# A change to a kernel

A Trainium2 kernel in raw Bass. Each change is traced through the code before it is run; then its result is given, and at the end why.

## The inputs

From the reference program:

~~~python
D_MODEL = 1024
BATCH = 1
SEQ = 256
DEPTH = 2
CHUNK = 64
D_HEAD = 64
QBLOCK = 128
ROPE_THETA = 10000.0
EPS = 1e-6
A_HEADS = 4
A_DV = 2 * D_HEAD
B_HEADS = 8
B_LOOKBACK = 8
B_BAND = (B_LOOKBACK + 1) * CHUNK
B_MAX_REL = 256
B_REL_SIZE = CHUNK + B_MAX_REL
C_HEADS = 4
C_DV = 2 * D_HEAD
N_BRANCH = 3
D_FF = 2816
A_QK = A_HEADS * 2 * D_HEAD
A_V = A_HEADS * A_DV
B_QKV = B_HEADS * D_HEAD
C_QK = C_HEADS * D_HEAD
C_V = C_HEADS * C_DV
SPLITS = (A_QK, A_QK, A_V, B_QKV, B_QKV, B_QKV, C_QK, C_QK, C_V, C_V, N_BRANCH * D_MODEL)
IN_COLS = sum(SPLITS)
DEPTH_2 = 1
GRID_W = 64
CTX_LEN = 256
D_MIX = D_MODEL
F_WIDTH = D_MIX // 4
N_FGROUPS = 4
FGROUP_DIM = F_WIDTH // N_FGROUPS
SSD_WIDTH = D_MIX - F_WIDTH
SSD_HEAD_DIM = 64
SSD_HEADS = SSD_WIDTH // SSD_HEAD_DIM
SSD_GROUPS = 4
HEADS_PER_GROUP = SSD_HEADS // SSD_GROUPS
D_STATE = 128
BC_WIDTH = SSD_GROUPS * D_STATE
CONV_DIM = SSD_WIDTH + 2 * BC_WIDTH
D_CONV = 7
CHUNK_2 = 128
XBC_OFF = F_WIDTH + SSD_WIDTH
def setup_inputs(seed=0):
    out = dict(first_inputs(seed))
    for name, value in second_inputs(seed + 1).items():
        if name != "x":
            out[name + "_2"] = value
    return out
def setup_inputs(seed=0):
    import zlib
    import numpy as np
    out = dict(_drawn_inputs(seed))
    spreads = {}
    factors = {'ffn1_norm': 3.332,
     'a_q_norm': 4.504,
     'a_k_norm': 4.52,
     'a_lambda_q1': 4.159,
     'a_subln': 4.328,
     'b_q_norm': 8.0,
     'b_k_norm': 8.0,
     'c_out_norm': 16.975,
     'ffn2_norm': 4.953,
     'b_ada_2': 13.679,
     'g_post_mix_2': 23.712,
     'g_post_ffn_2': 23.832,
     'conv_b_2': 46.529,
     'd_skip_2': 46.222,
     'g_ssd_2': 23.336,
     'a_lambda_q2': 3.685,
     'b_rel_bias': 3.731,
     'ctx_2': 8.0,
     'c_ctx_2': 7.156,
     'g_pre_mix_2': 7.481,
     'g_pre_ffn_2': 6.224,
     'a_log_2': 3.793}
    for name, (base, spread) in spreads.items():
        noise = np.random.default_rng([zlib.crc32(name.encode()), seed]).standard_normal(out[name].shape)
        drawn = base * np.exp(spread * noise) if base else spread * noise
        out[name] = __import__('jax').numpy.asarray(drawn.astype(out[name].dtype))
    for name, factor in factors.items():
        out[name] = (out[name] * factor).astype(out[name].dtype)
    return out
~~~

## The kernel

This version passes the check below. Parts that the changes do not touch are left out, as marked.

~~~python
import math
from contextlib import ExitStack
import numpy as np
import concourse.bass as bass
from concourse import mybir
F32 = mybir.dt.float32
F32R = mybir.dt.float32r
ALU = mybir.AluOpType
ACT = mybir.ActivationFunctionType
AX = mybir.AxisListType
P = 128
D = 1024
KT = D // P
S = 256
# ... lines 15 to 17 left out
FC = DFF // P
FI = FC // 2
# ... lines 20 to 27 left out
NGATE = 12
# ... lines 29 to 31 left out
LAYER_SLABS = FFN20 + FFN_SLABS
# ... lines 33 to 44 left out
def ada_of(f, i):
    return ADA_FFN * f + i - 2 if f < N_ADA // ADA_FFN and 2 <= i < 2 + ADA_FFN else None
ORDER = (("dt", 0), ("conv", 0), ("uz", 0), ("uz", 1), ("conv", 1), ("conv", 2), ("conv", 3), ("conv", 4), ("conv", 5),
# ... lines 48 to 50 left out
N_CTX = 6
# ... lines 52 to 55 left out
    after = {}
# ... lines 57 to 80 left out
    def done(self, ins):
        self.n += 1
        ins.then_inc(self.sem, 1)
        self.eng.wait_ge(self.sem, self.n)
# ... lines 85 to 100 left out
ROW = 64
NH = 12
NG = 4
XC = 6
# ... lines 105 to 109 left out
RB = 258
def build_program(nc, t):
# ... lines 112 to 132 left out
    ident = sb("ident", [P, P])
    ones = sb("ones", [P, P])
# ... lines 135 to 137 left out
    sel = sb("sel", [P, 32])
# ... lines 139 to 153 left out
    g0 = operand_base()
# ... lines 155 to 169 left out
    score0 = at("score0", [P, 8, P], F32, t0 + 4096)
    sq = at("sq", [P, KT, S], F32, t0)
    for first in (hhi0, g0, a0, c0, t0, base[0]):
# ... lines 173 to 177 left out
    pT = sb("pT", [P, 16, P])
# ... lines 179 to 186 left out
    m_hi = at("m_hi", [P, KT, S], F32R, hhi0)
# ... lines 188 to 268 left out
    ps = ctx.enter_context(nc.psum_tensor("ps", [P, 8, 512], F32))
    ps_flat = ps[:, :, :].rearrange("p b n -> p (b n)")
# ... lines 271 to 281 left out
    x_ready = sem("x_ready")
# ... lines 283 to 288 left out
    gate_scaled, gate_evac, sig_ready, hid_ready, hid_hi_ready, hid_lo_ready = (
        sem(n) for n in ("gate_scaled", "gate_evac", "sig_ready", "hid_ready", "hid_hi_ready", "hid_lo_ready"))
# ... lines 291 to 294 left out
    att_free = sem("att_free")
    gsig_scaled, gsig_done = sem("gsig_scaled"), sem("gsig_done")
# ... lines 297 to 303 left out
    br_evac = sem("br_evac")
# ... lines 305 to 309 left out
    mods_evac, mods_summed, rows_evac = sem("mods_evac"), sem("mods_summed"), sem("rows_evac")
# ... lines 311 to 315 left out
    cdt_done, csums_done, h0_ready = (
        sem(n) for n in ("cdt_done", "csums_done", "h0_ready"))
# ... lines 318 to 336 left out
    NATT = 17
    TA, SA1, SA0, TB, WA, PVA, SB1, SB0, TC, WB1, PVB1, WB0, PVB0, SC, PVC, TYAB, TYC = range(NATT)
# ... lines 339 to 351 left out
    def _(sp):
# ... lines 353 to 364 left out
        for l in range(DEPTH):
            first = l * LAYER_SLABS
            for pos in range(LAYER_SLABS):
# ... lines 368 to 373 left out
                if l == 0 and pos == FFN20 + 8:
                    for dst, src in ((ctxT, "ctx"), (pc, "pc")):
                        sp.dma_start(dst.ap(), t[src]).then_inc(ctx_landed, 16)
                if l == DEPTH - 1 and pos == FFN20 + 8:
                    sp.wait_ge(m_ready, 2 * DEPTH)
                    for dst, src in ((dft_tok, "dft_tok"), (dft_chan, "dft_chan"), (tri, "tri")):
                        sp.dma_start(dst.ap(), t[src]).then_inc(tables_landed, 16)
# ... lines 381 to 388 left out
    def _(pool):
        step = Steps(pool, pool_step)
        def cut_lo(g):
            slot = PLACE[g] % NS
            pool.wait_ge(hi_done[slot], SPLITS[g])
            for c in (slice(0, SLAB // 2), slice(SLAB // 2, SLAB)):
                ins = pool.tensor_tensor(wlo[:, slot, c], raw[:, slot, c], whi[:, slot, c].bitcast(F32), ALU.subtract)
            ins.then_inc(lo_done[slot], 1)
# ... lines 397 to 429 left out
        for j in range(N_CTX):
# ... lines 431 to 433 left out
            for h in range(2):
                c = 2 * j + h
                if 1 <= c <= 10:
                    cols = slice(h * S, (h + 1) * S)
                    dst = cxs_t[:, c - 1, :] if c <= XC else cb_t[:, c - 1 - XC, :]
# ... lines 439 to 451 left out
        for p in range(5, WOUT20):
            for j in (2 * (p - 5), 2 * (p - 5) + 1):
                pool.wait_ge(conv_sig, j + 1)
                dst = xs_t[:, j, :] if j < XC else b_t[:, j - XC, :] if j < 10 else c_t[:, j - 10, :]
                pool.tensor_tensor(dst, pre[:, j % 3, :], cex[:, j % 3, :], ALU.mult).then_inc(conv_silu, 1)
# ... lines 457 to 485 left out
    def _(act):
        step = Steps(act, act_step)
        def cut_hi(g):
            if N_SLABS <= g < CTX0:
                return
            slot = PLACE[g] % NS
            act.wait_ge(landed[slot], 16 * (PLACE[g] // NS + 1))
            act.activation(whi[:, slot, :], raw[:, slot, :], ACT.Copy).then_inc(hi_done[slot], 1)
        def split_piece(n, j):
            if n == 0:
                act.wait_ge(x_landed[j], 16)
            else:
                act.wait_ge(x_ready, 4 * (n - 1) + j + 1)
# ... lines 499 to 507 left out
        def ada_evacuate(a, bank):
            ada_used(act, a)
            at_least(act, mods_summed, a)
            act.activation(ada_rows[:, :], ps[:, bank, 0:256], ACT.Copy).then_inc(rows_evac, 1)
# ... lines 512 to 521 left out
        def ffn(g0, f):
            def gate_sigmoid(i):
                act.wait_ge(gate_scaled, f * FI + i + 1)
                sigmoid(t_exp[:, :]).then_inc(sig_ready, 1)
            def hidden_hi(i):
                act.wait_ge(hid_ready, f * FI + i + 1)
                if i >= 2:
                    slab_used(act, g0 + down_at(i - 2))
                act.activation(hid_hi[i % 2][:, :, :], t_hid[:, :], ACT.Copy).then_inc(hid_hi_ready, 1)
            def ctx_half(j):
                return slice(S if j == 0 else 0, S if j == N_CTX - 1 else 2 * S)
            def ctx_conv(i):
                bank = 6 - 2 * (i % 2)
# ... lines 535 to 537 left out
                if j is not None:
                    cols = slice(0, S if j == N_CTX - 1 else 2 * S)
                    slab_used(act, CTX0 + j)
                    at_least(act, cconv_low, j - 1)
                    if j == 2:
                        act.wait_ge(cdt_done, 1)
                    act.activation(cpre[:, j % 2, cols], ps[:, bank, cols], ACT.Copy).then_inc(cpre_evac, 1)
# ... lines 545 to 554 left out
                if i == 8:
                    act.wait_ge(csums_done, 1)
                    act.activation(tail_c, ps[:, bank, 0:48], ACT.Exp).then_inc(tail_ready, 1)
            def ctx_tokens(i):
                bank = 6 - 2 * (i % 2)
# ... lines 560 to 563 left out
                for h in range(2):
                    c = 2 * j + h
                    if 1 <= c <= 10:
                        q = c - 1 if c <= XC else c - 1 - XC
# ... lines 568 to 573 stand in the diff
                act.wait_ge(cmod_ready, 1)
                slab_used(act, g0 - 1)
# ... lines 576 to 582 stand in the diff
                    ada_evacuate(ada_of(f, i), 6 - 2 * (i % 2))
                gate_sigmoid(i)
                if f == 2 and i == 1:
# ... lines 586 to 590 left out
                cut_hi(g0 + 3 * i + 3)
# ... lines 592 to 594 left out
                cut_hi(g0 + 3 * i + 4)
                if i < FI - 1:
                    cut_hi(g0 + 3 * i + 5)
        act.wait_ge(gains_landed, 16)
        act.dma_start(cvec[:, :], t["cvec"]).then_inc(cvec_landed, 16)
        act.dma_start(ones[:, :], t["ones"]).then_inc(ones_landed, 16)
        for dst, src in ((ident, "ident"), (rope_cos, "rope_cos"),
                         (rope_sin, "rope_sin"), (decay, "decay")):
            act.dma_start(dst.ap(), t[src]).then_inc(const_landed, 16)
# ... lines 604 to 608 left out
        for l in range(DEPTH):
# ... lines 610 to 639 left out
            def head_squares(qk, dst, g):
                act.wait_ge(proj_evac, NGRP * l + g)
                act.activation(dst, qk[:, :, :, :].rearrange("p t c n -> p (t c n)"), ACT.Square).then_inc(head_sq, 1)
            def small_rsqrt(k, width):
                act.wait_ge(stats_ready, 4 * l + k + 1)
# ... lines 645 to 653 stand in the diff
                    ins = act.activation(score[:, h, :], score[:, h, :], ACT.Exp,
                                         bias=small[:, 128 + 8 * k + h:129 + 8 * k + h],
                                         accum_out=small[:, 160 + 8 * k + h:161 + 8 * k + h])
                ins.then_inc(exps_ready, 1)
            def gate_exp(k):
                act.wait_ge(gsig_scaled, NGATE * l + k + 1)
# ... lines 660 to 668 left out
            small_rsqrt(0, 32)
            group(2)
            cut_hi(m + 8)
            cut_hi(m + 9)
            group(3)
# ... lines 674 to 683 stand in the diff
            cut_hi(m + 15)
            exps(0, score1)
            group(6)
            cut_hi(m + 16)
            cut_hi(m + 17)
            exps(1, score0)
            group(7)
            evacuate(TB, qkT[:, :, :], 2048)
# ... lines 692 to 694 left out
            evacuate(WA, pT[:, 0:12, :], 1536)
            cut_hi(m + 20)
            cut_hi(m + 21)
            evacuate(PVA, y_a[:, :, :], 1024)
# ... lines 699 to 703 left out
            evacuate(TC, qkT[:, 0:4, :], 1024)
            cut_hi(m + 24)
            exps(3, score0)
            small_rsqrt(2, 8)
# ... lines 708 to 710 left out
            evacuate(WB1, pT[:, :, :], 2048)
            cut_hi(m + 26)
            gate_exp(4)
# ... lines 714 to 720 stand in the diff
            cut_hi(m + 29)
            gate_exp(7)
            cut_hi(m + 30)
            evacuate(PVC, y_c[:, :, :], 1024)
            gate_exp(8)
            small_rsqrt(3, 8)
            cut_hi(m + 31)
            act.wait_ge(att_full, l * NATT + TYAB + 1)
            act.activation(yT_hi[:, 0:8, :], ps_flat[:, 2048:4096], ACT.Copy).then_inc(yT_hi_ready, 1)
# ... lines 730 to 737 left out
            act.activation(yT_hi[:, 8:12, :], ps_flat[:, 2048:3072], ACT.Copy).then_inc(yT_hi_ready, 1)
            cut_hi(m + 36)
            cut_hi(m + 37)
            for half in range(2):
                act.wait_ge(m_ready, 2 * l + half + 1)
                act.activation(m_hi[:, 4 * half:4 * half + 4, :], merged[:, 4 * half:4 * half + 4, :],
                               ACT.Copy).then_inc(m_hi_ready, 1)
                cut_hi(m + 38 + half)
# ... lines 746 to 762 left out
        for j in range(4):
            act.wait_ge(x_ready, 4 * NF3 - 3 + j)
# ... lines 765 to 793 left out
        def tokens(q):
            act.wait_ge(tok_done, q + 1)
            dst = xs_tok[:, :, 2 * q * P:(2 * q + 2) * P] if q < 3 else b_tok[:, :, 2 * (q - 3) * P:(2 * q - 4) * P]
            act.activation(dst.rearrange("p t (c n) -> p c t n", n=P), ps[:, 6, :].rearrange("p (c t n) -> p c t n", t=ST, n=P),
                           ACT.Copy).then_inc(tok_ready, 1)
# ... lines 799 to 805 left out
        for c, (kind, j) in enumerate(ORDER):
            if c == 6:
                act.wait_ge(dft1_done, 1)
                act.activation(w1[:, :, :], ps_flat[:, 2048:3072], ACT.Copy).then_inc(w1_ready, 1)
# ... lines 810 to 816 left out
            if kind == "dt":
                wait_chunk(act, c)
                act.activation(dtT[0:24, :], ps[0:24, c % 4, 0:S], ACT.Copy).then_inc(dtT_ready, 1)
# ... lines 820 to 827 left out
            else:
                wait_chunk(act, c)
                dst = u_t[:, j, :] if j < 2 else z_t[:, j - 2, :]
                act.activation(dst, ps[:, c % 4, 0:S], ACT.Copy).then_inc(uz_evac, 1)
            if c == 7:
                act.wait_ge(dft2_done, 1)
                act.activation(u_t[:, :, :], ps[:, 6, :], ACT.Copy).then_inc(dft_ready, 1)
# ... lines 835 to 843 left out
        act.activation(hhi[:, 0:2, :], u_t[:, :, :], ACT.Copy).then_inc(ycat_hi_ready, 1)
# ... lines 845 to 848 left out
        for j in range(1, 4):
            act.wait_ge(y_normed, j)
            act.activation(hhi[:, 2 * j:2 * j + 2, :], z_t[:, 2 * j - 2:2 * j, :], ACT.Copy).then_inc(ycat_hi_ready, 1)
# ... lines 852 to 876 left out
    def _(pe):
# ... lines 878 to 881 left out
        def ada(a, bank):
# ... lines 883 to 886 left out
            for j in range(2):
                for kk in range(4):
                    k = 4 * j + kk
                    ins = pe.matmul(ps[32 * kk:32 * kk + 32, bank, 0:256], c_pad[:, k, :], raw[:, slot, k * 256:(k + 1) * 256],
                                    start=(j == 0), stop=(j == 1), tile_position=(0, 32 * kk))
            ins.then_inc(used[slot], 1)
        def ada_sum(a, bank):
            pe.wait_ge(rows_evac, a + 1)
            cols = ada_rows[:, :].rearrange("p (m s n) -> p m s n", m=2, s=4)
            for q in range(4):
# ... lines 897 to 902 stand in the diff
            w_hi, w_lo = (w[:, slot, b * P:(b + 1) * P] for w in (whi, wlo))
            pe.matmul(out, w_hi, hi, start=start, stop=False, skip_group_check=skip)
            pe.matmul(out, w_lo, hi, start=False, stop=False, skip_group_check=skip)
            return pe.matmul(out, w_hi, lo, start=False, stop=stop, skip_group_check=skip)
        def token_sums(n, token_major):
            bank = 6 if token_major else 7
# ... lines 909 to 911 left out
            for k in range(2):
                ins = pe.matmul(ps[:, bank, 0:S], ones[:, :], sq[:, k, :], start=(k == 0), stop=(k == 1))
            if token_major:
                for tt in range(ST):
                    for k in range(2):
                        ins = pe.matmul(ps[:, bank, S + tt:S + tt + 1], sq[:, k, tt * P:(tt + 1) * P],
                                        ones[:, 0:1], start=(k == 0), stop=(k == 1))
            ins.then_inc(ssum_done, 1)
        def ffn(g0, f, n, h_hi, h_lo):
            def chunk(g, bank):
                slot = weights(g)
                for c in range(2):
                    for k in range(KT):
                        ins = block3(ps[:, bank, c * S:(c + 1) * S], slot, c * KT + k, h_hi[:, k, :],
                                     h_lo[:, k, :], start=(k == 0), stop=(k == KT - 1))
                ins.then_inc(used[slot], 1)
            def down(i):
                slot = weights(g0 + down_at(i))
                pe.wait_ge(hid_lo_ready, f * FI + i + 1)
# ... lines 931 to 937 left out
            def ctx_first(i):
                bank = 6 - 2 * (i % 2)
                j = ctx_of(f, i)
                if j is not None:
# ... lines 942 to 944 left out
                    for c in range(1 if j == N_CTX - 1 else 2):
                        for k in range(KT):
                            ins = block3(ps[:, bank, c * S:(c + 1) * S], slot, c * KT + k, hhi[:, k, :], hlo[:, k, :],
                                         start=(k == 0), stop=(k == KT - 1))
                    ins.then_inc(used[slot], 1)
                if i == 8:
# ... lines 951 to 953 left out
                    sums = (((GT, dAc[0][:, f_]), (ones[:, :], dAc[1][:, f_])), ((LT, dAc[0][:, b_]),),
                            ((GT, dAc[1][:, f_]),), ((LT, dAc[1][:, b_]), (ones[:, :], dAc[0][:, b_])))
                    for q, terms in enumerate(sums):
                        for t_, (lhs, rhs) in enumerate(terms):
                            ins = pe.matmul(ps[:, bank, 12 * q:12 * q + 12], lhs, rhs, start=(t_ == 0), stop=(t_ == len(terms) - 1))
                    ins.then_inc(csums_done, 1)
            def ctx_second(i):
                bank = 6 - 2 * (i % 2)
                if i == 3:
                    pe.wait_ge(cpre_evac, 2)
# ... lines 964 to 970 stand in the diff
                    if i == 8:
                        pe.wait_ge(tail_ready, 1)
                    pe.wait_ge(cconv_silu, j + 1)
                    for h in range(2):
                        c = 2 * j + h
                        if 1 <= c <= 10:
                            src = cxs_t[:, c - 1, :] if c <= XC else cb_t[:, c - 1 - XC, :]
                            for tt in range(ST):
                                ins = pe.transpose(ps[:, bank, h * S + tt * P:h * S + (tt + 1) * P],
                                                   src[:, tt * P:(tt + 1) * P], ident[:, :])
                    ins.then_inc(ctok_done, 1)
            def ctx_evacuated(i):
                if ctx_of(f, i) is not None:
# ... lines 984 to 988 left out
            at_least(pe, gate_evac, f * FI)
            at_least(pe, hid_ready, f * FI)
            for j in range(4):
                pe.wait_ge(h_lo_ready, 4 * n + j + 1)
                for half in range(2):
                    slot = weights(g0 + half) if j == 0 else PLACE[g0 + half] % NS
                    for c in range(2):
                        for k in (2 * j, 2 * j + 1):
                            ins = block3(ps[:, 4 + half, c * S:(c + 1) * S], slot, c * KT + k, h_hi[:, k, :], h_lo[:, k, :],
# ... lines 998 to 1000 left out
            if f == 2:
                pe.wait_ge(csq_ready, 1)
                for k in range(2):
                    ins = pe.matmul(ps[:, 7, S:2 * S], ones[:, :], csq[:, k, :], start=(k == 0), stop=(k == 1))
# ... lines 1005 to 1022 stand in the diff
                if i >= 2:
                    pe.wait_ge(hid_ready, f * FI + i - 1)
                elif n < NF3:
                    pe.wait_ge(var_ready, n + 1)
# ... lines 1027 to 1034 stand in the diff
            slot = weights(g0 + down_at(FI - 1))
            pe.wait_ge(hid_lo_ready, f * FI + FI)
            hi, lo = hid_hi[(FI - 1) % 2], hid_lo[(FI - 1) % 2]
            for m in range(KT):
                for k in range(2):
                    ins = block3(ps[:, m // 2, (m % 2) * S:(m % 2 + 1) * S], slot, k * KT + m,
# ... lines 1041 to 1044 left out
        for l in range(DEPTH):
# ... lines 1046 to 1048 left out
            def group(g):
                if g >= 2:
                    pe.wait_ge(proj_evac, NGRP * l + g - 1)
                for half in range(2):
                    slot = weights(m + PROJ0 + 2 * g + half)
                    for kk in range(4):
                        k = 4 * half + kk
# ... lines 1056 to 1063 left out
                            ins = pe.matmul(out, h_lo, w_hi, start=False, stop=(k == KT - 1))
                    ins.then_inc(used[slot], 1)
                if g == 0:
# ... lines 1067 to 1075 stand in the diff
                for j in range(4):
                    for par in range(2):
                        rows = slice(64 * par, 64 * par + 64)
                        c = 2048 + (4 * par + j) * width
# ... lines 1080 to 1092 stand in the diff
                                     h1lo[:, kk, :], start=(kk == 0), stop=(kk == KT - 1))
                ins.then_inc(used[slot], 1)
            def q_and_k(qk, heads_per_tile_cols):
                return [qk[:, tt, part, c * P:(c + 1) * P] for part in range(2)
                        for c in range(heads_per_tile_cols) for tt in range(ST)]
            def values(h):
                cols = slice(h * P, (h + 1) * P)
                pe.matmul(ps[:, 5, cols], pT[:, 3 * h, :], vA[:, 0, cols], start=True, stop=False)
                pe.matmul(ps[:, 5, cols], pT[:, 3 * h + 1, :], vA[:, 1, cols], start=False, stop=True)
                return pe.matmul(ps[:, 4, cols], pT[:, 3 * h + 2, :], vA[:, 0, cols], start=True, stop=True)
# ... lines 1103 to 1109 left out
            stage(TA)
# ... lines 1111 to 1113 left out
            stage(SA1)
            scores(SA1, S)
            group(6)
            stage(SA0)
            scores(SA0, P)
            group(7)
            stage(TB)
# ... lines 1121 to 1123 left out
            stage(WA)
            pe.wait_ge(w_ready, l + 1)
            transposes(WA, [src for h in range(AH)
                            for src in (score1[:, h, 0:P], score1[:, h, P:S], score0[:, h, :])])
            gate_slab(0)
            stage(PVA)
# ... lines 1130 to 1132 left out
            stage(SB1)
            scores(SB1, S)
            gate_slab(1)
            stage(SB0)
            scores(SB0, P)
            gate_slab(2)
# ... lines 1139 to 1145 stand in the diff
            transposes(WB1, [score1[:, p, kt * P:(kt + 1) * P] for p in range(8) for kt in range(2)])
            gate_slab(5)
            stage(PVB1)
            for p in range(8):
                for kt in range(2):
# ... lines 1151 to 1159 stand in the diff
                ins = pe.matmul(ps[:, 4, b_head(p)], pT[:, p, :], vB[:, 0, b_head(p)], start=True, stop=True)
            ins.then_inc(att_full, 1)
            gate_slab(7)
            stage(SC)
# ... lines 1164 to 1172 left out
            gate_slab(8)
            stage(PVC)
            for h in range(CH):
                cols = slice(h * P, (h + 1) * P)
                pe.matmul(ps[:, 4, cols], pTC[:, h, 0, 0:P], vC[:, 0, cols], start=True, stop=True)
                for kt in range(2):
                    ins = pe.matmul(ps[:, 5, cols], pTC[:, h, kt, P:S], vC[:, kt, cols],
                                    start=(kt == 0), stop=(kt == 1))
            ins.then_inc(att_full, 1)
            gate_slab(9)
# ... lines 1183 to 1193 stand in the diff
                if q == 4:
                    stage(NATT)
# ... lines 1196 to 1203 stand in the diff
                                     start=(k == 0), stop=(k == 3))
                ins.then_inc(used[slot], 1)
            def wout(q, half):
                slot = weights(m + WOUT0 + q) if half == 0 else PLACE[m + WOUT0 + q] % NS
# ... lines 1208 to 1214 stand in the diff
            wout(0, 0)
            wout(1, 0)
            wout(0, 1)
# ... lines 1218 to 1223 left out
        def sums2(k, count, bank, src, waits):
            for j in range(count):
                if j % 2 == 0:
                    pe.wait_ge(sq2_ready, waits[j // 2])
                ins = pe.matmul(ps[:, bank, 0:S], ones[:, :], src[:, j, :], start=(j == 0), stop=(j == count - 1))
            ins.then_inc(sum2_done, 1)
        b2 = BLOCK2_0
        pe.wait_ge(x_ready, 4 * NF3 - 3)
        sums2(0, KT, 0, sq[:, :, :], [1, 2, 3, 4])
        def state(d, g, bank, pairs):
            for j, (lhs, rhs) in enumerate(pairs):
                ins = pe.matmul(ps[:, bank + 2 * d + g // 2, (g % 2) * S:(g % 2) * S + 192], lhs[:, g * P:(g + 1) * P],
                                rhs[:, g * 192:(g + 1) * 192], start=(j == 0), stop=(j == len(pairs) - 1))
            return ins
        pe.wait_ge(hid_ready, 2 * DEPTH * FI)
# ... lines 1239 to 1249 left out
        for j in range(4):
            pe.wait_ge(hx_lo_ready, j + 1)
            if j == 0:
                pe.wait_ge(var2_ready, 1)
                pe.wait_ge(x_ready, 4 * NF3)
# ... lines 1255 to 1261 left out
        def projection(c):
            slot = weights(b2 + c // 2)
            before, j = ORDER[c - 4]
            pe.wait_ge({"dt": dtT_ready, "conv": conv_ready, "uz": uz_evac}[before], j + 1)
# ... lines 1266 to 1380 left out
        def wout(q, first, last):
            slot = weights(b2 + WOUT20 + q) if first == 0 else PLACE[b2 + WOUT20 + q] % NS
            for c in range(2):
                for k in range(first, last):
                    if q == 0 and c == 0 and k % 2 == 0:
                        pe.wait_ge(ycat_lo_ready, k // 2 + 1)
                    ins = block3(ps[:, 4 + q, c * S:(c + 1) * S], slot, c * KT + k, hhi[:, k, :], hlo[:, k, :],
# ... lines 1388 to 1403 left out
    def _(dve):
        step = Steps(dve, dve_step)
        done = step.done
# ... lines 1407 to 1416 stand in the diff
            slot = PLACE[g] % NS
            dve.wait_ge(hi_done[slot], SPLITS[g])
            tt_(wlo[:, slot, :], raw[:, slot, :], whi[:, slot, :].bitcast(F32), ALU.subtract).then_inc(lo_done[slot], 1)
        def token_scale(n, width):
            bank = 6 if width == RB else 7
            dve.wait_ge(ssum_done, n + 1)
            dve.tensor_scalar(var[:, 0:width], ps[:, bank, 0:width], 1.0 / D, EPS, ALU.mult, ALU.add)\
# ... lines 1424 to 1427 left out
        def mods_out(a, bank):
            dve.wait_ge(mods_summed, a + 1)
            done(dve.transpose(ada_turned[:, :], ps[:, bank, 256:320]))
            dve.tensor_copy(mods_raw[:, 2 * a:2 * a + 2, :],
                            ada_turned[:, :].rearrange("p (m n) -> p m n", m=2)[:, :, 0:2]).then_inc(mods_evac, 1)
# ... lines 1433 to 1447 left out
        def add_ffn(g0, f):
            def update(j):
# ... lines 1450 to 1453 left out
                x2 = xT[:, 2 * j:2 * j + 2, :].rearrange("p a b -> p (a b)")
                dve.scalar_tensor_tensor(x2, ps[:, j, :], 0.5, x2, ALU.mult, ALU.add).then_inc(x_ready, 1)
# ... lines 1456 to 1460 left out
        def modulation(first, last):
            m = slice(first, last)
            dve.wait_ge(ctx_landed, 32)
            dve.wait_ge(mods_evac, last // 2)
# ... lines 1465 to 1470 left out
        def dt_plus(v):
            dve.wait_ge(dt_exp, v + 1)
            dve.tensor_scalar(dabs[v], du[v], 1.0, None, ALU.add).then_inc(dt_u, 1)
# ... lines 1474 to 1487 left out
        def ctx_conv(j, h):
            c = 2 * j + h
            if 1 <= c <= 10:
                q = c - 1
                cols = slice(h * S, (h + 1) * S)
                dve.wait_ge(cpre_evac, j + 1)
                at_least(dve, cconv_silu, j - 1)
                src, dst = cpre[:, j % 2, cols], cpost[:, j % 2, cols]
                done(dve.tensor_scalar(dst, src, conv_w[:, q, mid:mid + 1], conv_b[:, q:q + 1], ALU.mult, ALU.add))
                for d in (-3, -2, -1, 1, 2, 3):
                    lo, hi = max(0, -d), S - max(0, d)
                    done(dve.scalar_tensor_tensor(dst[:, lo:hi], src[:, lo + d:hi + d], conv_w[:, q, mid + d:mid + d + 1],
                                                  dst[:, lo:hi], ALU.mult, ALU.add))
                ins = dve.tensor_scalar(ccex[:, j % 2, cols], dst, LOWEST, None, ALU.max)
                if h == 1 or c == 10:
                    ins.then_inc(cconv_low, 1)
        def ffn(g0, f):
            r2b = rscale[:, 0:S].unsqueeze(1).to_broadcast([P, 2, S])
            pair = "p (a b) -> p a b"
            def gate(i):
                bank = 4 + 2 * (i % 2)
                slab_used(dve, g0 + 3 * i - 1 if i else g0)
                tt_(t_gate[:, :].rearrange(pair, a=2), ps[:, bank, :].rearrange(pair, a=2), r2b, ALU.mult)\
                    .then_inc(gate_evac, 1)
                dve.wait_ge(gate_evac, f * FI + i + 1)
                dve.tensor_scalar(t_exp[:, :], t_gate[:, :], LOWEST, None, ALU.max).then_inc(gate_scaled, 1)
                done(tt_(t_up[:, :].rearrange(pair, a=2), t_gate[:, :].rearrange(pair, a=2), r2b, ALU.mult))
            def up(i):
                bank = 5 + 2 * (i % 2)
                dve.wait_ge(sig_ready, f * FI + i + 1)
                done(tt_(t_up[:, :], t_up[:, :], t_exp[:, :], ALU.mult))
                slab_used(dve, g0 + 3 * i if i else g0 + 1)
                tt_(t_hid[:, :], ps[:, bank, :], t_up[:, :], ALU.mult).then_inc(hid_ready, 1)
            def hidden_lo(i):
                dve.wait_ge(hid_hi_ready, f * FI + i + 1)
                tt_(hid_lo[i % 2][:, :, :].rearrange("p a b -> p (a b)"), t_hid[:, :],
# ... lines 1524 to 1531 stand in the diff
                cut_lo(g0 + 3 * i + 2)
                if f == 3 and 0 <= i - 3 < N_CTX:
                    ctx_conv(i - 3, 0)
                up(i)
# ... lines 1536 to 1543 stand in the diff
                else:
                    hidden_lo(i)
                    cut_lo(g0 + 3 * i + 3)
                if f == 3 and 0 <= i - 3 < N_CTX:
                    ctx_conv(i - 3, 1)
                cut_lo(g0 + 3 * i + 4)
                if f == 2 and i == 2:
                    modulation(0, 2 * KT)
                    done(dve.tensor_scalar(amix[:, :, :], mods[:, KT:2 * KT, :], 1.0, None, ALU.add))
# ... lines 1553 to 1555 left out
                if f == 2 and i == 4:
                    dve.wait_ge(cnorm_ready, 1)
                    for k in range(KT):
                        ins = dve.tensor_scalar(ctxT[:, k, :], ctxT[:, k, :], amix[:, k, 1:2], mods[:, k, 1:2], ALU.mult, ALU.add)
# ... lines 1560 to 1582 left out
        for l in range(DEPTH):
# ... lines 1584 to 1590 left out
            if l == 1:
                dve.wait_ge(csum_done, 1)
                dve.tensor_scalar(cvar[:, :], ps[:, 7, S:2 * S], 1.0 / D, EPS, ALU.mult, ALU.add).then_inc(cvar_ready, 1)
            if l == 0:
# ... lines 1595 to 1601 left out
                tt_(sel[:, :], sel[:, :], ident[:, 96:128], ALU.add).then_inc(c_ready, 1)
# ... lines 1603 to 1617 left out
            dve.tensor_reduce(lam_v, prod, AX.X, ALU.add).then_inc(lam_ready, 1)
# ... lines 1619 to 1630 left out
            def small_rsqrt(k, width, scale):
                dve.wait_ge(step.sem, step.n)
                dve.tensor_scalar(small[:, 0:width], small[:, 0:width], scale, EPS, ALU.mult, ALU.add)\
                   .then_inc(stats_ready, 1)
                dve.wait_ge(stats_rsq, 4 * l + k + 1)
                done(newton(small[:, 0:width], small[:, 32:32 + width], small[:, 64:64 + width],
                            small[:, 96:96 + width]))
# ... lines 1638 to 1677 left out
            def score_max(k, stage, score, keys, bias):
                dve.wait_ge(att_full, l * NATT + stage + 1)
# ... lines 1680 to 1684 left out
                ins.then_inc(att_free, 1)
                dve.wait_ge(att_free, l * NATT + stage + 1)
# ... lines 1687 to 1725 left out
            def gate_scale(k):
# ... lines 1727 to 1730 left out
                dve.tensor_scalar(g, g, LOWEST, None, ALU.max).then_inc(gsig_scaled, 1)
# ... lines 1732 to 1738 left out
            dve.wait_ge(att_free, l * NATT + PVA + 1)
# ... lines 1740 to 1748 left out
            def b_out(stage, tt, r):
                dve.wait_ge(att_full, l * NATT + stage + 1)
                split_h = "p (j c d) -> p j c d"
                inv = small[:, r:r + 8].rearrange("p (c j) -> p j c", c=2).unsqueeze(3).to_broadcast([P, 4, 2, HD])
                tt_(y_b[:, tt, :].rearrange(split_h, j=4, c=2), ps[:, 4, :].rearrange(split_h, j=4, c=2),
                    inv, ALU.mult).then_inc(att_free, 1)
# ... lines 1755 to 1777 left out
            ins.then_inc(att_free, 1)
# ... lines 1779 to 1781 left out
            dve.wait_ge(att_free, l * NATT + PVC + 1)
# ... lines 1783 to 1788 left out
            def transposed_lo(j, a, b):
                dve.wait_ge(yT_hi_ready, 2 * l + j + 1)
                tt_(yT_lo[:, a:b, :].rearrange("p a b -> p (a b)"), ps_flat[:, 2048:2048 + (b - a) * S],
                    yT_hi[:, a:b, :].rearrange("p a b -> p (a b)").bitcast(F32), ALU.subtract)\
                    .then_inc(att_free, 1)
# ... lines 1794 to 1797 left out
            cut_lo(m + 32)
            cut_lo(m + 33)
            dve.wait_ge(gsig_done, NGATE * (l + 1))
# ... lines 1801 to 1807 stand in the diff
                    tt_(mg, part, g, ALU.mult).then_inc(br_evac, 1)
                else:
                    tt_(g, part, g, ALU.mult).then_inc(br_evac, 1)
                    dve.wait_ge(br_evac, 6 * l + q + 1)
                    ins = tt_(mg, mg, g, ALU.add)
# ... lines 1813 to 1820 left out
                if q >= 4:
                    dve.wait_ge(m_hi_ready, 2 * l + half + 1)
                    c = slice(4 * half, 4 * half + 4)
                    tt_(m_lo[:, c, :], merged[:, c, :], m_hi[:, c, :].bitcast(F32), ALU.subtract)\
                        .then_inc(m_lo_ready, 1)
            cut_lo(m + 38)
            cut_lo(m + 39)
            wout0 = l * LAYER_SLABS + WOUT0
# ... lines 1829 to 1835 stand in the diff
            cut_lo(m)
            low(n + 2, 0)
            low(n + 2, 1)
# ... lines 1839 to 1848 left out
        update = add_ffn(DEPTH * LAYER_SLABS - FFN_SLABS, 2 * DEPTH - 1)
        for j in range(4):
            update(j)
        def norm2_start(k, bank, channels):
            dve.wait_ge(sum2_done, k + 1)
            dve.tensor_scalar(var2[:, :], ps[:, bank, 0:S], 1.0 / channels, EPS, ALU.mult, ALU.add).then_inc(var2_ready, 1)
# ... lines 1855 to 1857 left out
        def norm2(k, bank, channels):
            norm2_start(k, bank, channels)
# ... lines 1860 to 1883 left out
        def conv(j):
            dve.wait_ge(base_ready, j + 1)
            src, dst = (v.rearrange("p (r n) -> p r n", n=ROW)
# ... lines 1887 to 1978 left out
        def gated_add(banks, gate, signal):
            for j in range(4):
# ... lines 1981 to 1984 left out
                x2 = xT[:, 2 * j:2 * j + 2, :]
                tt_(x2, x2, gated[:, 2 * j:2 * j + 2, :], ALU.add).then_inc(signal, 1)
# ... lines 1987 to 2107 left out
~~~

## The check

Each version is built for the chip and then run in the instruction-level simulator with its race detector on. The run must end, and the outputs must be finite and agree with the reference within bounds. A version can fail by a data race, a semaphore race, a deadlock, NaN or inf, wrong values, a read of memory that it has not written, or a refusal by the build. The simulator fills memory that was never written with NaN and refuses most reads of bytes that still belong to an earlier tile. The race detector takes semaphore waits and drains, with what follows from them, as order. Queue order serves between TensorE's matmuls and transposes, except in the row-tile case below; on another engine it does not order a compute instruction's write after an earlier compute instruction's read, whatever the distance. It also counts as data races, when nothing orders them, two engines on one PSUM bank and 32-partition quadrant, reads included; two matmuls from different row tiles of one tiling mode into one bank and quadrant; and two Pool instructions in which different Q7 cores both read or both write the same 16 partitions, the cores being counted from each operand's start partition. A wait on an engine's compute instruction covers its earlier compute instructions. Most reads of SBUF or PSUM bytes last written under another tensor's name are refused, padding included.

## Change 1, to the kernel above

~~~diff
--- before.py
+++ after.py
@@ -568,6 +568,7 @@
                         dst = (cxs_tok if c <= XC else cb_tok)[:, :, q * P:(q + 1) * P]
                         ins = act.activation(dst, ps[:, bank, h * S:(h + 1) * S].rearrange("p (t n) -> p t n", n=P), ACT.Copy)
                 ins.then_inc(ctok_ready, 1)
+            cut_hi(g0 + 4)
             gate_sigmoid(0)
             hidden_hi(0)
             if f == 3:
@@ -576,7 +577,6 @@
                 for j in range(4):
                     c = slice(2 * j, 2 * j + 2)
                     act.activation(hhi[:, c, :], ctxT[:, c, :], ACT.Copy).then_inc(hc_hi_ready, 1)
-            cut_hi(g0 + 4)
             cut_hi(g0 + 5)
             for i in range(1, FI):
                 if ada_of(f, i) is not None:
@@ -645,9 +645,9 @@
                 step.done(act.activation(small[:, 32:32 + width], small[:, 0:width], ACT.Ln))
                 act.activation(small[:, 32:32 + width], small[:, 32:32 + width], ACT.Exp,
                                scale=-0.5).then_inc(stats_rsq, 1)
-            def evacuate(stage, dst, banks):
+            def evacuate(stage, dst, banks, first=2048):
                 act.wait_ge(att_full, l * NATT + stage + 1)
-                act.activation(dst, ps_flat[:, 2048:2048 + banks], ACT.Copy).then_inc(att_free, 1)
+                act.activation(dst, ps_flat[:, first:first + banks], ACT.Copy).then_inc(att_free, 1)
             def exps(k, score):
                 act.wait_ge(max_ready, 4 * l + k + 1)
                 for h in range(8):
@@ -674,10 +674,10 @@
             head_squares(qkB, sqB[:, :, :].rearrange("p a b -> p (a b)"), 4)
             cut_hi(m + 10)
             cut_hi(m + 11)
+            small_rsqrt(1, 32)
             group(4)
             evacuate(TA, qkT[:, :, :], 2048)
             cut_hi(m + 12)
-            small_rsqrt(1, 32)
             cut_hi(m + 13)
             group(5)
             cut_hi(m + 14)
@@ -714,7 +714,7 @@
             cut_hi(m + 27)
             act.wait_ge(cg_low, l + 1)
             sigmoid(tmp[:, 0, :]).then_inc(cg_sig, 1)
-            evacuate(WB0, pT[:, 0:8, :], 1024)
+            evacuate(WB0, pT[:, 0:8, :], 1024, 2560)
             gate_exp(5)
             cut_hi(m + 28)
             gate_exp(6)
@@ -897,6 +897,12 @@
                 ins = pe.matmul(ps[32 * q:32 * q + 32, bank, 256:320].rearrange("p (m n) -> p m n", m=2), sel[:, :],
                                 cols[:, :, q, :], start=True, stop=True, tile_position=(0, 32 * q))
             ins.then_inc(mods_summed, 1)
+        def settle(bank):
+            cols = ones[:, :].rearrange("p (m s n) -> p m s n", m=2, s=2)
+            for q in range(4):
+                ins = pe.matmul(ps[32 * q:32 * q + 32, bank, 256:320].rearrange("p (m n) -> p m n", m=2), sel[:, :],
+                                cols[:, :, q % 2, :], start=True, stop=True, tile_position=(0, 32 * q))
+            return ins
         LE, GE, GT, LT = (tri[:, j, :] for j in range(4))
         dAc, dAx = ([dA[v][:, 24 * i:24 * i + 24] for i in range(2)] for v in range(2))
         def block3(out, slot, b, hi, lo, start, stop, skip=False):
@@ -964,7 +970,7 @@
                     for tt in range(ST):
                         ins = pe.transpose(ps[:, bank, 24 * tt:24 * tt + 24], cpre[0:24, 0, tt * P:(tt + 1) * P],
                                            ident[0:24, 0:24])
-                    ins.then_inc(cdt_done, 1)
+                    settle(bank).then_inc(cdt_done, 1)
                 j = i - 5
                 if 0 <= j < N_CTX:
                     pe.wait_ge(cpre_evac, min(i - 1, N_CTX))
@@ -1005,18 +1011,25 @@
                 ins.then_inc(csum_done, 1)
             if n < NF3:
                 token_sums(n, False)
+            if f > 0:
+                settle(6)
             for i in range(1, FI):
                 if i >= 2:
                     pe.wait_ge(gate_evac, f * FI + i - 1)
                     if ada_of(f, i - 1) is not None:
-                        pe.wait_ge(mods_evac, ada_of(f, i - 1) + 1)
+                        pe.wait_ge(rows_evac, ada_of(f, i - 1) + 1)
+                    if ada_of(f, i - 2) is not None:
+                        pe.wait_ge(mods_evac, ada_of(f, i - 2) + 1)
                     if f == 3:
                         ctx_evacuated(i - 1)
                 chunk(g0 + 3 * i - 1, 4 + 2 * (i % 2))
-                a = ada_of(f, i)
+                a, before = ada_of(f, i), ada_of(f, i - 1)
+                if a is not None or before is not None:
+                    pe.wait_ge(gate_evac, f * FI + i)
                 if a is not None:
-                    pe.wait_ge(gate_evac, f * FI + i)
                     ada(a, 6 - 2 * (i % 2))
+                if before is not None:
+                    ada_sum(before, 6 - 2 * (i % 2))
                 if f == 3:
                     pe.wait_ge(gate_evac, f * FI + i)
                     ctx_first(i)
@@ -1027,8 +1040,6 @@
                     if f == 2:
                         pe.wait_ge(cvar_ready, 1)
                 chunk(g0 + 3 * i, 5 + 2 * (i % 2))
-                if a is not None:
-                    ada_sum(a, 6 - 2 * (i % 2))
                 if f == 3:
                     ctx_second(i)
                 down(i - 1)
@@ -1067,9 +1078,9 @@
                     token_sums(n + 1, True)
             def stage(k):
                 at_least(pe, att_free, l * NATT + k)
-            def transposes(k, tiles):
+            def transposes(k, tiles, first=2048):
                 for j, tile in enumerate(tiles):
-                    ins = pe.transpose(ps_flat[:, 2048 + j * P:2048 + (j + 1) * P], tile, ident[:, :])
+                    ins = pe.transpose(ps_flat[:, first + j * P:first + (j + 1) * P], tile, ident[:, :])
                 ins.then_inc(att_full, 1)
             def scores(k, width):
                 tt = 1 if width == S else 0
@@ -1080,13 +1091,15 @@
                         ins = pe.matmul(ps_flat[:, c:c + width], qkT[rows, j, tt * P:(tt + 1) * P],
                                         qkT[rows, 4 + j, 0:width], start=True, stop=True)
                 ins.then_inc(att_full, 1)
-            def gate_slab(k):
+            def gate_slab(k, settled=False):
                 bank = (k + 2) % 4
                 if k < 4:
                     pe.wait_ge(proj_evac, NGRP * l + (8 if k < 2 else 9))
                 else:
                     pe.wait_ge(gsig_scaled, NGATE * l + k - 3)
                 slot = weights(m + GATE0 + k)
+                if settled:
+                    settle(bank)
                 for c in range(2):
                     for kk in range(KT):
                         ins = block3(ps[:, bank, c * S:(c + 1) * S], slot, c * KT + kk, h1hi[:, kk, :],
@@ -1139,7 +1152,7 @@
             stage(TC)
             pe.wait_ge(qk_ready, 3 * l + 3)
             transposes(TC, q_and_k(qkC, 2))
-            gate_slab(3)
+            gate_slab(3, True)
             gate_slab(4)
             stage(WB1)
             pe.wait_ge(exps_ready, 4 * l + 3)
@@ -1151,9 +1164,9 @@
                     ins = pe.matmul(ps[:, 4, b_head(p)], pT[:, 2 * p + kt, :], vB[:, kt, b_head(p)],
                                     start=(kt == 0), stop=(kt == 1))
             ins.then_inc(att_full, 1)
-            stage(WB0)
+            stage(PVB1)
             pe.wait_ge(exps_ready, 4 * l + 4)
-            transposes(WB0, [score0[:, p, :] for p in range(8)])
+            transposes(WB0, [score0[:, p, :] for p in range(8)], 2560)
             gate_slab(6)
             stage(PVB0)
             for p in range(8):
@@ -1183,11 +1196,13 @@
             stage(TYAB)
             pe.wait_ge(y_ready, 3 * l + 2)
             transposes(TYAB, [y[:, tt, c * P:(c + 1) * P] for y in (y_a, y_b) for c in range(4) for tt in range(ST)])
-            gate_slab(10)
+            gate_slab(10, True)
             gate_slab(11)
             stage(TYC)
-            pe.wait_ge(gsig_scaled, NGATE * l + NGATE)
+            pe.wait_ge(gsig_scaled, NGATE * l + NGATE - 2)
             for q in range(6):
+                if q == 1:
+                    pe.wait_ge(gsig_scaled, NGATE * l + NGATE)
                 if q == 3:
                     pe.wait_ge(y_ready, 3 * l + 3)
                     transposes(TYC, [y_c[:, tt, c * P:(c + 1) * P] for c in range(4) for tt in range(ST)])
@@ -1196,8 +1211,10 @@
                 if q >= 2:
                     pe.wait_ge(br_evac, 6 * l + q - 1)
                 slot = weights(m + BR0 + q)
+                if q == 3:
+                    settle(0)
                 for mm in range(4):
-                    c = (q % 2) * 1024 + mm * S
+                    c = (1 - q % 2) * 1024 + mm * S
                     for k in range(4):
                         kk = 4 * (q // 2) + k
                         ins = block3(ps_flat[:, c:c + S], slot, mm * 4 + k, yT_hi[:, kk, :], yT_lo[:, kk, :],
@@ -1208,7 +1225,7 @@
                 pe.wait_ge(m_lo_ready, 2 * l + half + 1)
                 for c in range(2):
                     for k in range(4 * half, 4 * half + 4):
-                        ins = block3(ps[:, q, c * S:(c + 1) * S], slot, c * KT + k, m_hi[:, k, :],
+                        ins = block3(ps[:, (q + 2) % 4, c * S:(c + 1) * S], slot, c * KT + k, m_hi[:, k, :],
                                      m_lo[:, k, :], start=(c == 0 and k == 0), stop=(k == KT - 1), skip=True)
                 if half == 1:
                     ins.then_inc(used[slot], 1)
@@ -1407,10 +1424,9 @@
         def tt_(out, a, b, op):
             return dve.tensor_tensor(out, a, b, op)
         def newton(v, r0, s, out):
-            done(tt_(s, r0, r0, ALU.mult))
+            done(dve.scalar_tensor_tensor(s, r0, -0.5, r0, ALU.mult, ALU.mult))
             done(tt_(s, s, v, ALU.mult))
-            done(dve.tensor_scalar(s, s, -0.5, 1.5, ALU.mult, ALU.add))
-            return tt_(out, r0, s, ALU.mult)
+            return dve.scalar_tensor_tensor(out, s, 1.5, r0, ALU.add, ALU.mult)
         def cut_lo(g):
             if N_SLABS <= g < CTX0:
                 return
@@ -1524,8 +1540,8 @@
                     hid_hi[i % 2][:, :, :].rearrange("p a b -> p (a b)").bitcast(F32),
                     ALU.subtract).then_inc(hid_lo_ready, 1)
             gate(0)
+            cut_lo(g0 + 4)
             up(0)
-            cut_lo(g0 + 4)
             hidden_lo(0)
             for i in range(1, FI):
                 gate(i)
@@ -1536,8 +1552,8 @@
                 if f == 3 and i == 3:
                     dve.wait_ge(cdt_done, 1)
                     dt_value(0, ps[:, 4, 0:48])
-                if ada_of(f, i) is not None:
-                    mods_out(ada_of(f, i), 6 - 2 * (i % 2))
+                if ada_of(f, i - 1) is not None:
+                    mods_out(ada_of(f, i - 1), 6 - 2 * (i % 2))
                 if i < FI - 1:
                     cut_lo(g0 + 3 * i + 3)
                     hidden_lo(i)
@@ -1801,7 +1817,7 @@
             for q in range(6):
                 branch, half = q // 2, q % 2
                 slab_used(dve, m + BR0 - PROJ0 + q)
-                part = ps_flat[:, half * 1024:(half + 1) * 1024]
+                part = ps_flat[:, (1 - half) * 1024:(2 - half) * 1024]
                 g = gate_sig[:, branch * KT + 4 * half:branch * KT + 4 * half + 4, :].rearrange("p a b -> p (a b)")
                 mg = merged[:, 4 * half:4 * half + 4, :].rearrange("p a b -> p (a b)")
                 if branch == 0:
@@ -1829,7 +1845,7 @@
             def add_mixer(j):
                 slab_used(dve, wout0 + j)
                 x2 = xT[:, 2 * j:2 * j + 2, :].rearrange("p a b -> p (a b)")
-                tt_(x2, x2, ps[:, j, :], ALU.add).then_inc(x_ready, 1)
+                tt_(x2, x2, ps[:, (j + 2) % 4, :], ALU.add).then_inc(x_ready, 1)
             m = l * LAYER_SLABS + FFN20
             add_mixer(0)
             add_mixer(1)
~~~

### Trace

1. Hunks, in order.
- ACT `cut_hi(g0 + 4)` and DVE `cut_lo(g0 + 4)` move ahead of `gate_sigmoid(0)` and `up(0)`.
- `evacuate` gains `first`; WB0 uses ps_flat 2560:3584.
- ACT `small_rsqrt(1, 32)` moves above `group(4)` and `evacuate(TA)`.
- New `settle(bank)`: four matmuls into columns 256:320. It is called after the cdt transposes, on bank 6 for f > 0, in gate slabs 3 and 10, and at branch q = 3.
- `ada_sum` and `mods_out` run one iteration later.
- PE's WB0 waits stage(PVB1).
- Branch parts swap bank pairs; the first branch wait becomes NGATE-2.
- wout and `add_mixer` use bank (q+2)%4.
- `newton` uses fused operations.

2. Early cuts. Could DVE block at `cut_lo(g0 + 4)` before `up(0)`? It waits `hi_done`, which ACT now produces before `gate_sigmoid(0)`. ACT needs only `landed`. PE's chunks g0 and g0+1 need neither the sigmoid nor `up(0)`, so slots they release become free. The slot count NS is not printed, but nothing printed makes g0+4's landing depend on hidden 0. No cycle is shown.

3. `small_rsqrt(1)`. ACT now waits `stats_ready` 4l+2 before `evacuate(TA)` and `cut_hi(m + 12)`. Its squares come from `head_squares(qkB, ..., 4)`, issued before it. Could DVE need TA's evacuation or cut m+12 before those statistics? The DVE lines 1638 to 1677 are left out, so no printed line shows such a cycle.

4. WB0 in banks 5 and 6. 2560 = 5*512, so 1024 columns cover banks 5 and 6. PVB1 writes bank 4 and DVE `b_out` reads bank 4. Stage(PVB1) waits att_free 17l+10, so WB1's evacuation of banks 4 to 7 is finished. ACT overwrites pT[0:8] while PVB1 may read pT? `evacuate` waits att_full 17l+12, PE's WB0 increment, which follows PVB1 in PE order; closed.

5. att_free now gets two unordered increments, DVE for PVB1 and ACT for WB0. Could a wait be met by the wrong one? The next printed PE wait is `stage(PVB0)`, 17l+12. After value 10 it needs both. `stage(WB0)`, the wait for 11, is gone. PVB0 cannot add to the count before that wait. DVE's printed later wait is PVC+1 = 15, also past both.

6. `settle` operands. `ones` is [128,128], viewed as m=2, s=2, n=32; the selected view is [128,2,32], and the output 256:320 is 2 by 32. `sel` is [128,32], giving 32 output partitions at 32q. All use K=128 at row tile 0, so only column tiles differ, the same form as `ada_sum`. Both operands were used by PE in f = 0 before the first settle.

7. Does settle spoil live data? At f=3, i=3 the bank is 4. PE waited `cpre_evac` 2 and wrote transposes to columns 0:48. Settle's start clears written bits, not data, as the Trainium skill's PSUM page states, and the transposes are complete. `cdt_done` comes on the last settle matmul, so the DVE read of 0:48 is after it. For f > 0, bank 6 is settled after `h_lo_ready` 4n+4, a DVE increment beyond the prior phase's reads; chunk i=1 then starts both column halves with k==0. Gate slab 3 is bank 1 after `proj_evac`; slab 10 is bank 0 after gsig_scaled 7, hence slab 6 (bank 0) is read. Both halves start at kk==0, so the ones product is overwritten.

8. ada at a middle trip, f=0, i=5: a=3, before=2, bank 4. PE waits gate_evac 5, which covers gate(4) on bank 4. It writes rows into columns 0:256, then, after rows_evac 3, writes sum 2 into 256:320. ACT could read bank 4 during that sum? `at_least(act, mods_summed, a)` waits 3, so sum 2 is finished.

9. DVE's `mods_out(2, 4)` waits the same mods_summed 3. Could it read bank 4 beside ACT's row evacuation, a collision even for reads? On DVE `up(5)` stands before `mods_out`, and waits `sig_ready` for trip 5. ACT issues `gate_sigmoid(5)` after `ada_evacuate(3, 4)`, and a wait on a compute instruction covers the engine's earlier compute instructions. The reads are ordered.

10. Reuse: at i=6 the gate chunk takes bank 4. PE waits rows_evac 4 (ada_of 5 is 3) and mods_evac 3 (ada_of 4 is 2), so both readers of bank 4 are done. First trip i=2: a=0, before None; ACT waits mods_summed 0. Last: the final sum falls one trip after the final ada. ADA_FFN is left out; `modulation(0, 16)` needs eight evacuations before f=2, i=2, and any range ending at i=9 gives sum and `mods_out` at i=10, inside FI = 11. `ada_rows` is rewritten only after mods_summed a, so the previous sum has read it.

11. Branch banks. gate_slab bank is (k+2)%4: slabs 8, 9, 10, 11 sit in 2, 3, 0, 1. q=0 writes columns 1024:2048, banks 2 and 3, after gsig_scaled 12l+10, so slabs 8 and 9 are read. q=1 writes banks 0 and 1 after 12l+12. DVE's `part` uses (1-half)*1024, the same swap. q=3 waits br_evac 6l+2, so q=1's banks 0 and 1 are read before `settle(0)`; mm=1 restarts columns 256:512. q=5 has banks 0 and 1, q=4 has 2 and 3.

12. wout(0,0) and wout(1,0) write banks 2 and 3 after m_lo_ready 2l+1, following DVE's read of q=4. `wout(0, 1)` waits 2l+2 before any printed or later use of banks 0 and 1. `add_mixer(j)` reads (j+2)%4, matching. The clear at c=0, k=0 still comes once per bank. FFN down matmuls follow h values derived from all four DVE adds.

13. newton: s = -0.5*r0*r0, then s*v, then (s+1.5)*r0. This is the same value, and `done` stands between dependent operations. The last operation is returned for its caller's increment.

14. The printed ordering holds throughout. The riskiest new access is DVE's sum read beside ACT's row read in one bank, closed by `dve.wait_ge(sig_ready, f * FI + i + 1)`. The unprinted DVE order around `small_rsqrt(1)` is the remaining risk, with a deadlock as its form. The forecast is a pass.

Verdict before the run: it passes the check (chance of passing: 80 in 100).

### Result

The version passed the check.

## Why change 1 passed

A near version failed with a data race:

~~~text
PsumBankConflict: PSUM bank conflict (core 0): DVE READ(ps) and the earlier PE WRITE(ps) both use PSUM bank 2, partitions 0-31, and nothing orders them: the earlier instruction is PE instruction #3037 and engine DVE is only synchronized with PE instructions through #3028.
Prior Instruction I-6201 :  PE Matmult wait:S[slab_lo_done4]>=13 out=[dt.float32@ps_set+1280:[[4096, 32], [1, 64]]] in=[dt.float32@ones_57_set:[[128, 128], [64, 2], [1, 32]], dt.float32@sel_61_set:[[32, 128], [1, 32]]] start_tensor_calc=True stop_tensor_calc=True tile_size=(128, 32) tile_position=(0, 0) 
[cut]
~~~

From that version to this one:

~~~diff
--- before.py
+++ after.py
@@ -1213,5 +1213,5 @@
                 slot = weights(m + BR0 + q)
                 if q == 3:
-                    settle(2)
+                    settle(0)
                 for mm in range(4):
                     c = (1 - q % 2) * 1024 + mm * S
~~~

The easiest place to break is the extra write to PSUM at `q == 3`. `settle(0)` writes bank 0, columns 256:320. For q = 3 the destination is `c = (1 - q % 2) * 1024 + mm * S`, which starts at 0, in banks 0 and 1. Their last reader is DVE's q = 1 `part`. `pe.wait_ge(br_evac, 6 * l + q - 1)`, 6l+2 at q = 3, is reached only when DVE has evacuated q = 0 and q = 1, so the banks are free.

That wait does not cover q = 2, whose products lie in 1024:2048, banks 2 and 3. The near version wrote `settle(2)` after the same wait. Its message shows a PE Matmult at `ps_set+1280`, which is 2·512 + 256, bank 2, built from `ones` and `sel`. DVE's READ of bank 2 is synchronized only through PE #3028, not #3037. The DVE read is likely q = 2's `part`; the message does not give its line.

Disjoint columns would not help. The rule, from the check and the Trainium skill's PSUM page, is that two engines must not be in one bank and 32-partition quadrant unordered, reads included. In `settle(0)`, the following `start=(k == 0)` products then overwrite columns 256:320.

On a chip. No chip run of this version is shown, and a pass in the simulator leaves that open.

The trace in hindsight. The forecast was right. Step 11 decided it: it matched `settle(0)` with br_evac 6l+2 and placed q = 1 in banks 0 and 1, and q = 0 and q = 4 in banks 2 and 3; it did not name q = 2, which the same formula puts in banks 2 and 3. Steps 2 and 3 rested on left-out lines (NS, and the DVE order around `small_rsqrt(1, 32)`); the result settles that neither deadlocks in the simulator. Step 7 took `h_lo_ready` as a DVE increment, which is not printed. Step 10 assumed an ADA range ending at i = 9, since ADA_FFN is left out; the pass settles that doubt for this build.

To carry over. When extra PE matmuls are put into a PSUM bank between pipelined products that alternate bank pairs, check which bank's last reader the wait just before them covers, by bank and quadrant rather than by column.
